# A change to a kernel

A Trainium2 kernel in Tile. Each change is traced through the code before it is run; then its result is given, and at the end why.

## The reference

~~~python
import math
import jax, jax.numpy as jnp
from jax import lax
import numpy as np
D_MODEL = 1024
BATCH = 1
SEQ = 1024
DEPTH = 2
N_A_LAYERS = DEPTH // 2
N_B_LAYERS = DEPTH - N_A_LAYERS
A_HEADS = 8
A_HEAD_DIM = D_MODEL // A_HEADS // 2
B_HEADS = 16
B_HEAD_DIM = D_MODEL // B_HEADS
D_FF = 2816
CONV_WIDTH = 3
N_BUCKETS = 32
MAX_DISTANCE = 128
Q_BLOCK = 128
RMS_EPS = 1e-6
SUBLN_EPS = 1e-5
NEG_INF = -1e30
kernel_name = "yoco_diffattn_fox_convffn"
def rms_norm(x, gain, eps=RMS_EPS):
    xf = x.astype(jnp.float32)
    y = xf * lax.rsqrt(jnp.mean(xf * xf, axis=-1, keepdims=True) + eps)
    return (y * gain.astype(jnp.float32)).astype(x.dtype)
def t5_bucket(dist):
    max_exact = N_BUCKETS // 2
    d = jnp.maximum(dist, 0)
    log_ratio = jnp.log(jnp.maximum(d, 1).astype(jnp.float32) / max_exact) / math.log(MAX_DISTANCE / max_exact)
    large = jnp.minimum(max_exact + (log_ratio * (N_BUCKETS - max_exact)).astype(jnp.int32), N_BUCKETS - 1)
    return jnp.where(d < max_exact, d, large)
def lambda_init_fn(layer_idx):
    return 0.8 - 0.6 * math.exp(-0.3 * layer_idx)
def diff_attention(x, w_qkv, w_o, lam_q1, lam_k1, lam_q2, lam_k2, subln_g, rel_bias, lambda_init):
    B, S, _ = x.shape
    qkv = x @ w_qkv
    nq = 2 * A_HEADS * A_HEAD_DIM
    q, k, v = jnp.split(qkv, [nq, 2 * nq], axis=-1)
    q = q.reshape(B, S, A_HEADS, 2, A_HEAD_DIM).astype(jnp.float32) * (A_HEAD_DIM ** -0.5)
    k = k.reshape(B, S, A_HEADS, 2, A_HEAD_DIM).astype(jnp.float32)
    v = v.reshape(B, S, A_HEADS, 2 * A_HEAD_DIM).astype(jnp.float32)
    lam = (jnp.exp(jnp.sum(lam_q1.astype(jnp.float32) * lam_k1.astype(jnp.float32)))
           - jnp.exp(jnp.sum(lam_q2.astype(jnp.float32) * lam_k2.astype(jnp.float32)))
           + lambda_init)
    outs = []
    for i in range(S // Q_BLOCK):
        q0 = i * Q_BLOCK
        k_end = q0 + Q_BLOCK
        dist = jnp.arange(q0, k_end)[:, None] - jnp.arange(k_end)[None, :]
        bias = jnp.moveaxis(rel_bias[t5_bucket(dist)].astype(jnp.float32), -1, 0)
        logits = jnp.einsum('bqhcd,bkhcd->bchqk', q[:, q0:k_end], k[:, :k_end]) + bias[None, None]
        logits = jnp.where(dist >= 0, logits, NEG_INF)
        p = jax.nn.softmax(logits, axis=-1)
        attn = p[:, 0] - lam * p[:, 1]
        outs.append(jnp.einsum('bhqk,bkhe->bqhe', attn, v[:, :k_end]))
    o = jnp.concatenate(outs, axis=1)
    o = rms_norm(o, subln_g, SUBLN_EPS) * (1.0 - lambda_init)
    return o.reshape(B, S, A_HEADS * 2 * A_HEAD_DIM).astype(x.dtype) @ w_o
def shared_kv(h, kv_norm, w_kvf, b_f):
    B, S, _ = h.shape
    kvf = rms_norm(h, kv_norm) @ w_kvf
    k, v, f_logit = jnp.split(kvf, [B_HEADS * B_HEAD_DIM, 2 * B_HEADS * B_HEAD_DIM], axis=-1)
    k = k.reshape(B, S, B_HEADS, B_HEAD_DIM).astype(jnp.float32)
    v = v.reshape(B, S, B_HEADS, B_HEAD_DIM).astype(jnp.float32)
    log_f = jax.nn.log_sigmoid(f_logit.astype(jnp.float32) + b_f.astype(jnp.float32))
    c = jnp.cumsum(log_f, axis=1)
    return k, v, jnp.transpose(c, (0, 2, 1))
def forgetting_attention(x, w_q, w_o, k, v, c):
    B, S, _ = x.shape
    q = (x @ w_q).reshape(B, S, B_HEADS, B_HEAD_DIM).astype(jnp.float32) * (B_HEAD_DIM ** -0.5)
    outs = []
    for i in range(S // Q_BLOCK):
        q0 = i * Q_BLOCK
        k_end = q0 + Q_BLOCK
        dist = jnp.arange(q0, k_end)[:, None] - jnp.arange(k_end)[None, :]
        decay = c[:, :, q0:k_end, None] - c[:, :, None, :k_end]
        logits = jnp.einsum('bqhd,bkhd->bhqk', q[:, q0:k_end], k[:, :k_end]) + decay
        logits = jnp.where(dist >= 0, logits, NEG_INF)
        p = jax.nn.softmax(logits, axis=-1)
        outs.append(jnp.einsum('bhqk,bkhd->bqhd', p, v[:, :k_end]))
    o = jnp.concatenate(outs, axis=1)
    return o.reshape(B, S, B_HEADS * B_HEAD_DIM).astype(x.dtype) @ w_o
def conv_ffn(x, w_in, conv_w, conv_b, w_out):
    u = x @ w_in
    u = lax.conv_general_dilated(u, conv_w[:, None, :].astype(u.dtype), window_strides=(1,),
                                 padding=[(CONV_WIDTH - 1, 0)],
                                 dimension_numbers=('NWC', 'WIO', 'NWC'),
                                 feature_group_count=2 * D_FF) + conv_b
    gate, val = jnp.split(u, 2, axis=-1)
    return (jax.nn.gelu(gate) * val) @ w_out
def setup_inputs(seed: int = 0) -> dict:
    key = jax.random.key(seed)
    ks = iter(jax.random.split(key, 32))
    nrm = lambda shape, s: jax.random.normal(next(ks), shape, jnp.float32) * s
    gain = lambda shape: 1.0 + nrm(shape, 0.05)
    D, F = D_MODEL, D_FF
    return {
        "x": nrm((BATCH, SEQ, D), 1.0),
        "rel_bias": nrm((N_BUCKETS, A_HEADS), 0.2),
        "a_norm_pre": gain((N_A_LAYERS, D)),
        "a_norm_post": gain((N_A_LAYERS, D)),
        "a_w_qkv": nrm((N_A_LAYERS, D, 3 * 2 * A_HEADS * A_HEAD_DIM), D ** -0.5),
        "a_lam_q1": nrm((N_A_LAYERS, A_HEAD_DIM), 0.1),
        "a_lam_k1": nrm((N_A_LAYERS, A_HEAD_DIM), 0.1),
        "a_lam_q2": nrm((N_A_LAYERS, A_HEAD_DIM), 0.1),
        "a_lam_k2": nrm((N_A_LAYERS, A_HEAD_DIM), 0.1),
        "a_subln": gain((N_A_LAYERS, 2 * A_HEAD_DIM)),
        "a_w_o": nrm((N_A_LAYERS, 2 * A_HEADS * A_HEAD_DIM, D), D ** -0.5),
        "kv_norm": gain((D,)),
        "w_kvf": jnp.concatenate([nrm((D, 2 * B_HEADS * B_HEAD_DIM), D ** -0.5),
                                  nrm((D, B_HEADS), 0.1 * D ** -0.5)], axis=-1),
        "b_f": 3.0 + nrm((B_HEADS,), 0.1),
        "b_norm_pre": gain((N_B_LAYERS, D)),
        "b_norm_post": gain((N_B_LAYERS, D)),
        "b_w_q": nrm((N_B_LAYERS, D, B_HEADS * B_HEAD_DIM), D ** -0.5),
        "b_w_o": nrm((N_B_LAYERS, B_HEADS * B_HEAD_DIM, D), D ** -0.5),
        "ffn_norm_pre": gain((DEPTH, D)),
        "ffn_norm_post": gain((DEPTH, D)),
        "ffn_w_in": nrm((DEPTH, D, 2 * F), D ** -0.5),
        "ffn_conv_w": nrm((DEPTH, CONV_WIDTH, 2 * F), CONV_WIDTH ** -0.5),
        "ffn_conv_b": nrm((DEPTH, 2 * F), 0.02),
        "ffn_w_out": nrm((DEPTH, F, D), F ** -0.5),
    }
def reference(x, rel_bias, a_norm_pre, a_norm_post, a_w_qkv, a_lam_q1, a_lam_k1, a_lam_q2, a_lam_k2,
              a_subln, a_w_o, kv_norm, w_kvf, b_f, b_norm_pre, b_norm_post, b_w_q, b_w_o,
              ffn_norm_pre, ffn_norm_post, ffn_w_in, ffn_conv_w, ffn_conv_b, ffn_w_out):
    h = x
    for l in range(DEPTH):
        if l < N_A_LAYERS:
            a = diff_attention(rms_norm(h, a_norm_pre[l]), a_w_qkv[l], a_w_o[l],
                               a_lam_q1[l], a_lam_k1[l], a_lam_q2[l], a_lam_k2[l],
                               a_subln[l], rel_bias, lambda_init_fn(l))
            h = h + rms_norm(a, a_norm_post[l])
        else:
            if l == N_A_LAYERS:
                k_sh, v_sh, c_sh = shared_kv(h, kv_norm, w_kvf, b_f)
            j = l - N_A_LAYERS
            a = forgetting_attention(rms_norm(h, b_norm_pre[j]), b_w_q[j], b_w_o[j], k_sh, v_sh, c_sh)
            h = h + rms_norm(a, b_norm_post[j])
        f = conv_ffn(rms_norm(h, ffn_norm_pre[l]), ffn_w_in[l], ffn_conv_w[l], ffn_conv_b[l], ffn_w_out[l])
        h = h + rms_norm(f, ffn_norm_post[l])
    return h
_drawn_inputs = setup_inputs
def setup_inputs(seed=0):
    import zlib
    import numpy as np
    out = dict(_drawn_inputs(seed))
    spreads = {}
    factors = {'a_lam_q1': 8.0, 'b_norm_pre': 3.897}
    for name, (base, spread) in spreads.items():
        noise = np.random.default_rng([zlib.crc32(name.encode()), seed]).standard_normal(out[name].shape)
        drawn = base * np.exp(spread * noise) if base else spread * noise
        out[name] = __import__('jax').numpy.asarray(drawn.astype(out[name].dtype))
    for name, factor in factors.items():
        out[name] = (out[name] * factor).astype(out[name].dtype)
    return out
~~~

## The kernel

This version passes the check below. Parts that the changes do not touch are left out, as marked.

~~~python
import math
from contextlib import ExitStack
import concourse.bass as bass
import concourse.tile as tile
from concourse import mybir
from concourse._compat import with_exitstack
F32 = mybir.dt.float32
F32R = mybir.dt.float32r
BF16 = mybir.dt.bfloat16
AF = mybir.ActivationFunctionType
ALU = mybir.AluOpType
P = 128
D = 1024
S = 1024
NB = S // P
HALF = 512
HA = 8
HB = 16
FF = 2816
NJ = FF // P
EPS = 1e-6
SUB_EPS = 1e-5
LAM0 = 0.8 - 0.6 * math.exp(0.0)
NBUF = {"x": 16, "wr": 2, "w": 8, "t": 28}
class Weights:
    def __init__(self, k, reqs):
        self.k, self.reqs = k, reqs
        self.used = self.loaded = self.split = self.gains = 0
        self.raw, self.done = {}, {}
    def load(self, n):
        while self.loaded < min(n, len(self.reqs)):
            ap, gain, shape = self.reqs[self.loaded]
            size = shape[0] * shape[1]
            t = self.k.tile("wr", tag="wr")
            self.k.nc.sync.dma_start(out=t[:, :size], in_=ap)
            self.raw[self.loaded] = t
            self.loaded += 1
            self.gained(self.loaded - 1)
    def gained(self, n):
        while self.gains < n:
            _, gain, shape = self.reqs[self.gains]
            if gain is not None:
                v = self.raw[self.gains][:, :shape[0] * shape[1]].rearrange("p (a b) -> p a b", a=shape[0])
                self.k.nc.gpsimd.tensor_tensor(
                    out=v, in0=v, in1=gain.unsqueeze(2).to_broadcast([P, shape[0], shape[1]]), op=ALU.mult
                )
            self.gains += 1
    def coming(self):
        if self.used < len(self.reqs):
            self.make(self.used + (2 if self.reqs[self.used][2][0] == 4 else 1))
    def make(self, n):
        self.load(n)
        self.gained(min(n, len(self.reqs)))
        while self.split < min(n, len(self.reqs)):
# ... lines 55 to 58 left out
            hi, lo = (self.k.tile(n, F32R, tag="x" if len(shape) == 3 else "w") for n in ("wh", "wl"))
# ... lines 60 to 66 left out
    def next(self, ahead=0, far=2):
        i = self.used
        self.used += 1
        self.make(i + 1)
        self.load(i + 1 + far)
        self.make(i + 1 + ahead)
        return self.done.pop(i)
class Kernel:
    def __init__(self, tc, ctx, a, out):
        self.tc, self.nc, self.a, self.out = tc, tc.nc, a, out
        self.const = ctx.enter_context(tc.tile_pool(name="const", bufs=1))
        self.stat = ctx.enter_context(tc.tile_pool(name="stat", bufs=2))
        self.pools = {k: ctx.enter_context(tc.tile_pool(name=k, bufs=n)) for k, n in NBUF.items()}
        self.dram = ctx.enter_context(tc.tile_pool(name="dram", bufs=1, space=bass.MemoryType.DRAM))
        psum = ctx.enter_context(tc.tile_pool(name="ps", bufs=1, space=bass.MemoryType.PSUM))
        self.ps = psum.tile([P, 8 * HALF], F32, name="ps")
        self.n = 0
        self.mlast = [6, 7]
        self.held = None
    def tile(self, name, dt=F32, shape=None, tag="t"):
        self.n += 1
        shape = shape or [P, 4 * (256 + HB) if tag in ("w", "wr") else D]
        return self.pools[tag].tile(shape, dt, tag=tag, name=f"{name}{self.n}")
    def small(self, shape, name, dt=F32):
        return self.const.tile(shape, dt, name=name)
    def bank(self, b, n=HALF):
        return self.ps[:, b * HALF:b * HALF + n]
    def mbank(self, hold=False):
        b = next(b for b in self.mlast if b != self.held)
        self.used_bank(b)
        if hold:
            self.held = b
        return b
    def used_bank(self, b):
        self.mlast.remove(b)
        self.mlast.append(b)
    def setup(self):
        nc, a = self.nc, self.a
        self.gain = self.small([P, 5, 8], "gain")
        self.ident = self.small([P, P], "ident")
        self.mask = self.small([P, P], "mask")
        self.mhalf = self.small([P, 8], "mhalf")
        self.subg = self.small([P, 1], "subg")
        self.cconst = self.small([P, HA], "cconst")
        self.neglam = self.small([P, 1], "neglam")
        nc.vector.memset(self.mhalf, -0.5)
    def setup_more(self):
# ... lines 114 to 117 left out
        lt = self.tile("lam")
        for i, n in enumerate(("lam_q1", "lam_k1", "lam_q2", "lam_k2")):
            nc.sync.dma_start(out=lt[:, i * 64:(i + 1) * 64], in_=a[n].to_broadcast([P, 64]))
        ls = self.stat.tile([P, 4], F32, tag="lam", name="lams")
# ... lines 122 to 132 left out
    def bias_table(self):
# ... lines 134 to 137 left out
        hotr = self.tile("hotr", F32R)
        nc.vector.tensor_copy(out=hotr[0:33, :384], in_=hot[0:33, :384])
        wide = [self.tile("rbw", F32R, [P, HA, P]) for _ in range(2)]
# ... lines 141 to 143 left out
        self.stages = [self.tile("stage") for _ in range(4)]
# ... lines 145 to 153 left out
    def bias_store(self):
        self.rep = self.dram.tile([P, HA * 384], F32, name="rep")
        for q, stage in enumerate(self.stages):
            self.nc.sync.dma_start(out=self.rep[:, q * 768:(q + 1) * 768], in_=stage[:, :768])
        self.stages = None
    def strip(self, h):
        nc = self.nc
        t = self.tile("strip")
        nc.vector.tensor_copy(out=t[:, :768], in_=self.cconst[:, h:h + 1].to_broadcast([P, 768]))
        nc.sync.dma_start(
            out=t[:, 768:], in_=bass.AP(self.rep.tensor, self.rep.offset + 127 + h * 384, [[HA * 384 - 1, P], [1, 256]])
        )
        return t
    def rstd(self, out, ss, n, eps):
        nc = self.nc
        nc.gpsimd.tensor_scalar(out=out, in0=ss, scalar1=1.0 / n, scalar2=eps, op0=ALU.mult, op1=ALU.add)
        nc.gpsimd.tensor_tensor(out=out, in0=out, in1=self.mhalf[:, :out.shape[1]], op=ALU.pow)
    def square(self, src, ss, junk):
        return self.nc.scalar.activation(out=junk, in_=src, func=AF.Square, accum_out=ss)
    def transposes(self, xs, half, kcs, banks, gain):
        nc = self.nc
        for i, kc in enumerate(kcs):
# ... lines 176 to 180 left out
            if half == 0:
                if kc == 0:
                    self.xh, self.xl = [], []
                self.xh.append(self.tile("xh", F32R, tag=self.x_tag))
                self.xl.append(self.tile("xl", F32R, tag=self.x_tag))
# ... lines 186 to 190 left out
            else:
                g = self.gain[:, gain, kc:kc + 1]
                self.turned = nc.scalar.activation(out=hi, in_=self.bank(b), func=AF.Copy, scale=g)
                nc.vector.scalar_tensor_tensor(
                    out=lo, in0=self.bank(b), scalar=g, in1=hi, op0=ALU.mult, op1=ALU.subtract
                )
    def load_post(self, gpost):
        g = self.tile("gpost")
        self.nc.sync.dma_start(out=g, in_=gpost.to_broadcast([P, D]))
        return g
    def sweep_source(self, n):
        nc = self.nc
        half, j = divmod(2 * self.sourced, n)
        self.sourced += 1
        if half > 1:
            return
        for jj in (j, j + 1):
            src = self.source(half, jj)
            s = self.tile("src", F32R, [P, 2, HALF])
            nc.scalar.copy(out=s[:, 0], in_=src)
            nc.vector.tensor_tensor(out=s[:, 1], in0=src, in1=s[:, 0], op=ALU.subtract)
            self.parts.append(s)
# ... lines 213 to 233 left out
    def pump(self):
        if self.later:
            self.later.pop(0)()
    def flush(self):
        while self.later:
            self.later.pop(0)()
    def make_post(self, gpost_ap, h_in, h_out, final):
        nc = self.nc
        g = self.load_post(gpost_ap)
        st = self.stat.tile([P, 8, 4], F32, tag="post", name="post")
# ... lines 244 to 246 left out
        def old(tb):
            if tb < NB and tb not in hold:
                t = self.tile("hold")
                nc.sync.dma_start(out=t, in_=h_in[tb * P:(tb + 1) * P, :])
                hold[tb] = t
        def end(ps):
            tb = NB - 1
            self.flush()
            f, h = self.tile("f"), hold.pop(tb)
            half = [slice(0, HALF), slice(HALF, D)]
            ss, r = st[:, tb, 2:4], st[:, tb, 1:2]
            junk = self.tile("junk")
# ... lines 259 to 269 left out
        def post(tb, ps):
            if final and tb == NB - 1:
                return end(ps)
            f = self.tile("f")
# ... lines 274 to 290 left out
                    def third():
                        nc.vector.tensor_scalar(out=f, in0=h, scalar1=st[:, tb, 3:4], scalar2=None, op0=ALU.mult)
                        self.xs[tb] = f
# ... lines 294 to 296 left out
    def early(self, gain, t, banks=(0, 2, 4)):
        b0, b1, b2 = banks
        if t == 1:
            self.transposes([self.xs[i] for i in range(4)], 0, (0, 1), (b0, b0 + 1), gain)
        if t == 2:
            self.transposes([self.xs[i] for i in range(4)], 0, (2, 3), (b1, b1 + 1), gain)
        if t == 3:
            self.flush()
            self.transposes([self.xs[i] for i in range(4)], 0, (4, 5, 6, 7), (b2, b2 + 1, b0, b0 + 1), gain)
            self.second_half = lambda banks: self.transposes(
                [self.xs[i] for i in range(4, 8)], 1, range(8), banks, gain
            )
    def sweeps_begin(self, source, n, gpost, h_in, h_out, final):
        self.source, self.sourced, self.parts = source, 0, []
        self.sweep_post = self.make_post(gpost, h_in, h_out, final)
        self.sweep_source(n)
    def sweeps(self, n, gain, final):
        self.sweep(n, 0, self.sweep_post)
        self.x_tag = "x"
        self.sweep(n, 1, self.sweep_post, None if final else lambda t: self.early(gain, t))
        self.flush()
    def output_plan(self, gpost, h_in, h_out, gain, n, per):
# ... lines 319 to 321 left out
        def begin():
            self.mlast = [4, 5]
            o["post"] = self.make_post(gpost, h_in, h_out, False)
        def weight():
            o["w"].append(self.w.next(far=1))
        at = lambda step, *f: self.todo.setdefault(step, []).extend(f)
        first = n - per
        at(first, begin)
        for k in range(8):
            at(first + k * per // 8, weight)
        for tb in range(4):
            at(first + per // 4, lambda tb=tb: self.out_load(tb, 0, 6))
        eng = nc.gpsimd if per == NB else nc.vector
        at(first + 3 * per // 8, lambda: self.out_split(0, 0, 6, eng))
        for j in range(6):
            at(first + (3 + j) * per // 8, lambda j=j: self.out_mm(0, j, j + 1))
        at(n - 2, *[lambda tb=tb: self.out_load(tb, 6, 7) for tb in range(4)])
        for tb in range(1, 4):
            at(n - 2 + tb, lambda tb=tb: self.out_split(tb, 0, 6, nc.gpsimd))
        at(n + 4, *[lambda tb=tb: self.out_split(tb, 6, 7, nc.vector) for tb in range(4)])
        at(n + 4, *[lambda tb=tb: self.out_mm(tb, 0, 6) for tb in range(1, 4)])
        at(n + 4, *[lambda tb=tb: self.out_mm(tb, 6, 7) for tb in range(4)])
    def out_load(self, tb, c0, c1):
        r = self.out_state["raw"]
        if tb not in r:
            r[tb] = self.tile("oraw", shape=[P, 7, P])
        self.nc.sync.dma_start(
            out=r[tb][:, c0:c1], in_=self.o_dram[c0:c1, :, tb * P:(tb + 1) * P].rearrange("h p t -> p h t")
        )
    def out_split(self, tb, c0, c1, eng):
        nc, s = self.nc, self.out_state
        if tb not in s["part"]:
            s["part"][tb] = tuple(self.tile("o" + n, F32R, [P, 8, P], tag="w") for n in "hl")
        oh, ol = s["part"][tb]
        src = self.o_last[:, tb * P:(tb + 1) * P].unsqueeze(1) if c0 == 7 else s["raw"][tb][:, c0:c1]
        nc.scalar.copy(out=oh[:, c0:c1], in_=src)
        eng.tensor_tensor(out=ol[:, c0:c1], in0=src, in1=oh[:, c0:c1], op=ALU.subtract)
    def out_mm(self, tb, j0, j1):
        nc, s = self.nc, self.out_state
        oh, ol = s["part"][tb]
        b = 2 * ((tb + 3) % 4)
        for j in range(j0, j1):
            wh, wl = s["w"][j]
            for i, (o, wt) in enumerate(((oh, wh), (oh, wl), (ol, wh))):
                for c in range(2):
                    nc.tensor.matmul(
                        self.bank(b + c), o[:, j], wt[:, 0, c * HALF:(c + 1) * HALF],
                        start=j == 0 and i == 0, stop=j == 7 and i == 2,
                    )
# ... lines 371 to 391 left out
    def ffn(self, l, gpost, h_in, h_out, gain, final):
        nc = self.nc
        conv = self.const.tile([P, 2 * NJ, 4], F32, tag="conv", name=f"conv{l}")
        nc.sync.dma_start(out=conv, in_=self.a["conv"][l])
        g_dram = self.dram.tile([2, NJ, P, HALF], F32, name=f"g{l}")
# ... lines 397 to 399 left out
        def weights(j):
            if j == NJ:
                self.w.make(self.w.used + 2)
            if j < NJ and j not in w_t:
                w_t[j] = [self.w.next(far=1), self.w.next(far=2)]
        def sums(j):
            t = [self.tile("ws", F32R, [P, 2, 4, P]) for _ in range(4)]
            op = nc.gpsimd.tensor_tensor
            for i in range(2):
                g, v = w_t[j][0][i], w_t[j][1][i]
                a11, a12, a21, a22 = g[:, 0:4], g[:, 4:8], v[:, 0:4], v[:, 4:8]
                s1, s2, s3, s4 = (x[:, i] for x in t)
                op(out=s1, in0=a21, in1=a22, op=ALU.add)
                op(out=s2, in0=s1, in1=a11, op=ALU.subtract)
                op(out=s3, in0=a11, in1=a21, op=ALU.subtract)
                op(out=s4, in0=a12, in1=s2, op=ALU.subtract)
            s_t[j] = t
        def token_sums(eng, i, kcs):
            x = (self.xh, self.xl)[i]
            for kc in kcs:
                b11, b12 = (x[kc][:, c] for c in toks)
                b21, b22 = (x[kc + 4][:, c] for c in toks)
                t12, t34 = (self.tile("xs", F32R, [P, 2, HALF], tag="x") for _ in range(2))
# ... lines 423 to 429 left out
        def products(j, v, half):
            wh, wl = w_t[j][v]
            b = 4 * (j % 2) + 2 * v + half
            for kc in range(8):
                for i, (w, x) in enumerate(((wh, self.xh), (wh, self.xl), (wl, self.xh))):
                    nc.tensor.matmul(
                        self.bank(b), w[:, kc], x[kc][:, toks[half]], start=kc == 0 and i == 0, stop=kc == 7 and i == 2
                    )
        def winograd(j):
# ... lines 439 to 442 left out
            e = self.tile("e", shape=[P, 2, HALF])
            f = self.tile("f", shape=[P, 2, HALF])
            x = lambda half, k0: ([self.xh[k0 + k][:, toks[half]] for k in range(4)],
                                  [self.xl[k0 + k][:, toks[half]] for k in range(4)])
            sw = lambda n: (s[n - 1][:, 0], s[n - 1][:, 1])
            tw = lambda n: [[t_c[i, k][n - 1] for k in range(4)] for i in range(2)]
            def low(o, w, b, start=False):
                n = 0
                for k in range(4):
                    for i in range(2):
                        nc.tensor.matmul(o, w[i][:, k], b[1 - i][k], start=start and n == 0, stop=n == 7, skip_group_check=not start)
                        n += 1
            def main(o, w, half, start=False):
                for k in range(8):
                    nc.tensor.matmul(
                        o, w[:, k], self.xh[k][:, toks[half]], start=start and k == 0, stop=k == 7,
                        skip_group_check=not start,
                    )
            g = (gh, gl)
            add = lambda out, a, b: nc.vector.tensor_tensor(out=out, in0=a, in1=b, op=ALU.add)
            low(c11, [t[:, 0:4] for t in g], x(0, 0), True)
            nc.scalar.copy(out=e[:, 0], in_=c11)
# ... lines 465 to 483 left out
        def act(j, v):
            ps = self.ps[:, (4 * (j % 2) + 2 * v) * HALF:(4 * (j % 2) + 2 * v) * HALF + S]
            cw = conv[:, 2 * j + v]
            y = self.tile("y")
            nc.scalar.activation(out=y, in_=ps, func=AF.Identity, scale=cw[:, 2:3], bias=cw[:, 3:4])
            for k in (1, 2):
                nc.vector.scalar_tensor_tensor(
# ... lines 491 to 502 left out
        def source(half, j):
            for jj in (j - j % 2, j - j % 2 + 2, j - j % 2 + 4):
                k = (half, jj) if jj < NJ else (half + 1, jj - NJ)
                if k[0] < 2 and k not in loaded:
                    loaded[k] = self.tile("g", shape=[P, 2, HALF])
                    nc.sync.dma_start(
                        out=loaded[k], in_=g_dram[k[0], k[1]:k[1] + 2].rearrange("j p c -> p j c")
                    )
            t = loaded[half, j - j % 2]
            return t[:, j % 2]
# ... lines 513 to 538 left out
    def qk_pieces(self, unit):
# ... lines 540 to 542 left out
        def piece(which, half, part):
# ... lines 544 to 561 left out
            if half == 0 and which == "q":
                made["QS"] = [self.tile("qs", F32R) for _ in range(2)]
            elif half == 0:
                made["KH"] = [self.tile("kh", F32R) for _ in range(2)]
                made["KL"] = self.tile("kl", F32R)
# ... lines 567 to 591 left out
            if half == 1:
                made.pop("w" + which)
        return {(which, half): [lambda which=which, half=half, part=part: piece(which, half, part) for part in (0, 1)]
                for which in "qk" for half in (0, 1)}
    def v_pieces(self, pair, layer_b):
# ... lines 597 to 601 left out
        def piece(tb):
            if tb == 0:
                made["w"] = [self.w.next(), self.w.next()]
                made["V"] = [self.tile("v", F32R) for _ in range(4)]
                if gates:
                    made["f"] = self.tile("f", shape=[P, NB, HB])
# ... lines 608 to 639 left out
            if tb == 7:
                made.pop("w")
                if gates:
                    self.forget_gates(made.pop("f"))
        return [lambda tb=tb: piece(tb) for tb in range(NB)]
    def sbank(self, i):
        n = 1 if i < 4 else 2
        b = self.sring + self.sring % n
        self.sring = (b + n) % 4
        return b % 4
    def scores(self, made, c, i, b):
        nc = self.nc
        w = P * (i + 1)
        up = slice(c * 64, c * 64 + 64)
        first = min(512, max(256, w)) if w != 640 else 384
        start = b * HALF + (HALF - first if w > HALF else 0)
        for n0, n1 in ((0, first), (first, w)) if w > HALF else ((0, first),):
            o = self.ps[:, start + n0:start + n1]
            q = slice(i * P, (i + 1) * P)
            nc.tensor.matmul(o, made["QS"][c][:, q], made["KH"][c][:, n0:n1], start=True, stop=False)
            nc.tensor.matmul(o, made["QS"][c][up, q], made["KL"][up, n0:n1], start=False, stop=True)
        return self.ps[:, start:start + w]
    def softmax(self, s, t, other, w, mn, l):
        nc = self.nc
        nc.vector.tensor_tensor_reduce(
            out=t[:, :w], in0=s, in1=other, scale=1.0, scalar=3e38, op0=ALU.add, op1=ALU.min, accum_out=mn
        )
        nc.scalar.activation(out=t[:, :w], in_=t[:, :w], func=AF.Exp, scale=-1.0, bias=mn, accum_out=l)
    def turn(self, p, i, pt):
        nc = self.nc
        col = (i % 2) * P
        for j0 in range(0, i + 1, 4):
            n = min(4, i + 1 - j0)
            self.trot = (self.trot + 1) % 2
            b = 4 + self.trot
            for j in range(n):
                nc.tensor.transpose(
                    self.ps[:, b * HALF + j * P:b * HALF + (j + 1) * P], p[:, (j0 + j) * P:(j0 + j + 1) * P], self.ident
                )
            sg = j0 // 4
            if (0, sg) not in pt:
                pt[0, sg] = self.tile("pth", F32R, [P, 4, 256])
                pt[1, sg] = self.tile("ptl", F32R, [P, 4, 256])
            src = self.bank(b, n * P).rearrange("p (j q) -> p j q", j=n)
            hi, lo = (pt[x, sg][:, 0:n, col:col + P] for x in (0, 1))
            with self.tc.high_priority(50):
                nc.scalar.copy(out=hi, in_=src)
                nc.vector.tensor_tensor(out=lo, in0=src, in1=hi, op=ALU.subtract)
        if i % 2 == 0:
            j = i + 1
            for x in (0, 1):
                nc.gpsimd.tensor_scalar(
                    out=pt[x, j // 4][:, j % 4, 0:P], in0=self.ident, scalar1=0.0, scalar2=1.0,
                    op0=ALU.mult, op1=ALU.mult,
                )
    def row(self, cols, where):
        self.nc.sync.dma_start(out=where.rearrange("a (t p) -> p (a t)", p=P), in_=cols)
    def start_pieces(self, layer_b):
        v = self.v_pieces(0, layer_b)
        qk = self.qk_pieces(0)
        if not layer_b:
            with self.tc.issue_after(self.squared.ins):
                v[0]()
            with self.tc.issue_after(self.turned.ins):
                self.norm_second()
        for t in range(0 if layer_b else 1, 4):
            v[t]()
        for which in "qk":
            for f in qk[which, 0]:
                f()
        self.second_half((0, 1, 2, 3, 4, 5))
        for t in range(4, 8):
            v[t]()
        for which in "qk":
            for f in qk[which, 1]:
                f()
    def plan(self, n_steps, start, layer_b):
        out = {}
        last = -1
        per = n_steps // 4
        pre = 4 if layer_b else 0
        for p in range(4):
            f = []
            for u in (2 * p + 1, 2 * p + 2):
                if u < 8:
                    f.append((u, None))
            if p < 3:
                f.append((None, p + 1))
            for i in range(8 * len(f)):
                u, v = f[i // 8]
                k = 24 * p + i
                if k < pre:
                    step = -1
                elif k < 72:
                    step = start + (k - pre) * 3 * per // (72 - pre)
                else:
                    step = 3 * per + (k - 72) * per // 16
                last = max(last, step)
                out.setdefault(last, []).append((u, v, i % 8))
        made = {}
        def emit(step):
            for u, v, i in out.get(step, []):
                if (u, v) not in made:
                    if u is None:
                        made[u, v] = self.v_pieces(v, layer_b)
                    else:
                        qk = self.qk_pieces(u)
                        made[u, v] = [x for which in "qk" for half in (0, 1) for x in qk[which, half]]
                made[u, v][i]()
        return emit
    def go(self, n_steps, start, layer_b, front, turn, pv):
        fill = self.plan(n_steps, start, layer_b)
        fill(-1)
        n = 0
        while n < n_steps + 3 or any(k >= n for k in self.todo):
            self.step = n
            front(n)
            due = 0 <= n - 3 < n_steps and n % 2 == 0
            if layer_b and due:
                pv(n - 3)
            if 0 <= n - 2 < n_steps:
                turn(n - 2)
            if not layer_b and due:
                pv(n - 3)
            fill(n)
            for f in self.todo.pop(n, []):
                f()
            n += 1
    def after(self, steps, f):
        self.todo.setdefault(self.step + steps, []).append(f)
    def attention_a(self, h1):
        a = self.a
        self.units, self.values = {}, {}
        self.trot = self.sring = 0
        self.o_dram = self.dram.tile([HA, P, S], F32, name="o_a")
        self.r_dram = self.dram.tile([HA, S], F32, name="r_a")
        self.start_pieces(False)
        with self.tc.issue_after(self.loaded.ins), self.tc.issue_after(self.scaled.ins):
            self.setup_more()
        self.strips = {0: self.strip(0)}
        self.state = {}
        self.output_plan(a["a_norm_post"], a["x"], h1, 1, HA * NB, NB)
        self.go(HA * NB, 2, False, self.a_front, self.a_turn, self.a_pv)
    def a_front(self, n):
        if 0 <= n - 1 < HA * NB:
            self.a_combine(n - 1)
        if n >= HA * NB:
            return
        u, i = divmod(n, NB)
        w = P * (i + 1)
        if i == 0:
            self.state[u] = {"st": self.stat.tile([P, 6, 8], F32, tag="sta", name="sta"), "strip": self.strips.pop(u), "p": {}}
        if i == 6 and u + 1 < HA:
            self.strips[u + 1] = self.strip(u + 1)
        s = self.state[u]
        st = s["st"]
        p = []
        for c in range(2):
            sc = self.scores(self.units[u], c, i, self.sbank(i))
            t = self.tile("p")
            self.softmax(sc, t, s["strip"][:, S - w:], w, st[:, 2 + c, i:i + 1], st[:, c, i:i + 1])
            p.append(t)
        s["p"][i] = p
        if i == NB - 1:
            self.units.pop(u)
            s.pop("strip")
    def a_combine(self, n):
        nc = self.nc
        u, i = divmod(n, NB)
        s = self.state[u]
        w = P * (i + 1)
        st = s["st"]
        p0, p1 = s["p"][i]
        r = st[:, 4, i:i + 1]
        nc.vector.reciprocal(out=r, in_=st[:, 1, i:i + 1])
        nc.vector.scalar_tensor_tensor(
            out=r, in0=r, scalar=self.neglam, in1=st[:, 0, i:i + 1], op0=ALU.mult, op1=ALU.mult
        )
        nc.vector.scalar_tensor_tensor(out=p0[:, :w], in0=p1[:, :w], scalar=r, in1=p0[:, :w], op0=ALU.mult, op1=ALU.add)
        s["p"][i] = p0
    def a_turn(self, n):
        u, i = divmod(n, NB)
        s = self.state[u]
        if i % 2 == 0:
            s["pt", i // 2] = {}
        self.turn(s["p"].pop(i), i, s["pt", i // 2])
    def a_pv(self, n):
        nc = self.nc
        u, i = divmod(n, NB)
        s = self.state[u]
        g = i // 2
        if g == 0:
            s["o"] = self.tile("o")
        b = self.mbank()
        o = self.bank(b, 256)
        v = self.values[u // 2]["V"]
        for j in range(2 * g + 2):
            c = (j % 4) * 256 + (u % 2) * P
            vh, vl = v[j // 4][:, c:c + P], v[2 + j // 4][:, c:c + P]
            ph, pl = s["pt", g][0, j // 4][:, j % 4], s["pt", g][1, j // 4][:, j % 4]
            for k, (x, y) in enumerate(((vh, ph), (vh, pl), (vl, ph))):
                nc.tensor.matmul(o, x, y, start=j == 0 and k == 0, stop=j == 2 * g + 1 and k == 2)
        nc.scalar.copy(out=s["o"][:, g * 256:(g + 1) * 256], in_=o)
        s.pop(("pt", g))
        if g == 3:
            if u % 2 == 1:
                self.values.pop(u // 2)
            self.after(1, lambda: self.a_norm(u))
    def a_norm(self, u):
        nc = self.nc
        s = self.state[u]
        st, sq = s["st"], self.tile("sq")
        for half in (0, 1):
            b = self.mbank()
            for t in range(4):
                k = 4 * half + t
                nc.tensor.transpose(
                    self.ps[:, b * HALF + t * P:b * HALF + (t + 1) * P], s["o"][:, k * P:(k + 1) * P], self.ident
                )
            nc.scalar.activation(out=sq[:, half * HALF:(half + 1) * HALF], in_=self.bank(b), func=AF.Square)
        nc.vector.reduce_sum(out=st[:, 4], in_=sq.rearrange("p (t d) -> p t d", t=NB), axis=mybir.AxisListType.X)
        nc.vector.scalar_tensor_tensor(
            out=st[:, 2], in0=st[:, 0], scalar=SUB_EPS, in1=st[:, 0], op0=ALU.mult, op1=ALU.mult
        )
        nc.vector.scalar_tensor_tensor(
            out=st[:, 2], in0=st[:, 4], scalar=1.0 / P, in1=st[:, 2], op0=ALU.mult, op1=ALU.add
        )
        nc.gpsimd.tensor_tensor(out=st[:, 3], in0=st[:, 2], in1=self.mhalf, op=ALU.pow)
        self.row(st[:, 3], self.r_dram[u:u + 1, :])
        r = self.tile("r")
        nc.sync.dma_start(out=r, in_=self.r_dram[u:u + 1, :].to_broadcast([P, S]))
        def scale():
            o = s.pop("o")
            nc.vector.scalar_tensor_tensor(out=o, in0=o, scalar=self.subg, in1=r, op0=ALU.mult, op1=ALU.mult)
            if u == HA - 1:
                self.o_last = o
            else:
                nc.sync.dma_start(out=self.o_dram[u], in_=o)
            self.state.pop(u)
        self.after(2, scale)
    def forget_gates(self, f):
        nc, a = self.nc, self.a
        n = NB * HB
        t = self.tile("fg", shape=[P, 8, n])
        z, e, u, l, q, c, bf = (t[:, i] for i in range(7))
        tri = self.tile("tri")
        nc.sync.dma_start(out=tri[:, :256], in_=a["tri"])
        nc.sync.dma_start(out=bf[:, :HB], in_=a["b_f"].to_broadcast([P, HB]))
        by = lambda x: x.rearrange("p (t h) -> p t h", h=HB)
        nc.vector.tensor_tensor(out=by(z), in0=f, in1=bf[:, :HB].unsqueeze(1).to_broadcast([P, NB, HB]), op=ALU.add)
        nc.vector.scalar_tensor_tensor(out=e, in0=z, scalar=-1.0, in1=z, op0=ALU.mult, op1=ALU.max)
        nc.scalar.activation(out=e, in_=e, func=AF.Exp, scale=-1.0)
        nc.vector.tensor_scalar(out=u, in0=e, scalar1=1.0, scalar2=None, op0=ALU.add)
        nc.scalar.activation(out=l, in_=u, func=AF.Ln)
        nc.vector.scalar_tensor_tensor(out=e, in0=u, scalar=-1.0, in1=e, op0=ALU.add, op1=ALU.subtract)
        nc.vector.reciprocal(out=u, in_=u)
        nc.vector.tensor_tensor(out=e, in0=e, in1=u, op=ALU.mult)
        nc.vector.tensor_tensor(out=l, in0=e, in1=l, op=ALU.subtract)
        nc.vector.scalar_tensor_tensor(out=l, in0=z, scalar=0.0, in1=l, op0=ALU.min, op1=ALU.add)
        nc.vector.memset(q[:, :HB], 0.0)
        for tb in range(1, NB):
            nc.vector.tensor_tensor(
                out=q[:, tb * HB:(tb + 1) * HB], in0=q[:, (tb - 1) * HB:tb * HB], in1=l[:, (tb - 1) * HB:tb * HB],
                op=ALU.add,
            )
        self.gates_later = lambda: self.gates_sum(t, tri)
    def gates_sum(self, t, tri):
        nc = self.nc
        n = NB * HB
        z, e, u, l, q, c, bf = (t[:, i] for i in range(7))
        o = self.bank(4, n)
        nc.tensor.matmul(o, tri[:, 0:P], l, start=True, stop=False)
        nc.tensor.matmul(o, tri[:, P:2 * P], q, start=False, stop=True)
        self.ccol = self.small([P, NB, HB], "ccol")
        nc.vector.tensor_copy(out=self.ccol.rearrange("p t h -> p (t h)"), in_=o)
        self.ncol = self.small([P, NB, HB], "ncol")
        nc.vector.tensor_scalar(out=self.ncol, in0=self.ccol, scalar1=-1.0, scalar2=None, op0=ALU.mult)
        nc.tensor.transpose(self.bank(5, P), self.ccol.rearrange("p t h -> p (t h)"), self.ident)
        nc.vector.tensor_copy(out=c, in_=self.bank(5, P))
        self.c_dram = self.dram.tile([HB, S], F32, name="c")
        nc.sync.dma_start(out=self.c_dram.rearrange("h (t p) -> t h p", p=P), in_=c)
    def crow(self, h):
        t = self.tile("crow")
        self.nc.sync.dma_start(out=t, in_=self.c_dram[h:h + 1, :].to_broadcast([P, S]))
        return t
    def attention_b(self, h2, h3):
        a = self.a
        self.units, self.values = {}, {}
        self.trot = self.sring = 0
        self.o_dram = self.dram.tile([HB // 2, P, S], F32, name="o_b")
        self.r_dram = self.dram.tile([HB, S], F32, name="r_b")
        self.start_pieces(True)
        self.gates_later()
        self.crows = {0: self.crow(0)}
        self.state = {}
        self.output_plan(a["b_norm_post"], h2, h3, 2, HB * NB, 2 * NB)
        self.go(HB * NB, 2, True, self.b_front, self.b_turn, self.b_pv)
    def b_front(self, n):
        nc = self.nc
        if n >= HB * NB:
            return
        h, i = divmod(n, NB)
        u, c = divmod(h, 2)
        w = P * (i + 1)
        if i == 0:
            if c == 0:
                self.state[u] = {"p": {}}
            self.state[u]["st", c] = self.stat.tile([P, 3, 8], F32, tag="stb", name="stb")
            self.state[u]["crow"] = self.crows.pop(h)
        if i == 4 and h + 1 < HB:
            self.crows[h + 1] = self.crow(h + 1)
        s = self.state[u]
        st = s["st", c]
        t = self.tile("p")
        ct = self.ccol[:, i, h:h + 1]
        if i > 0 and h >= HB - 2:
            nc.scalar.activation(
                out=t[:, :w - P], in_=s["crow"][:, :w - P], func=AF.Identity, bias=self.ncol[:, i, h:h + 1]
            )
        elif i > 0:
            nc.vector.tensor_scalar(
                out=t[:, :w - P], in0=s["crow"][:, :w - P], scalar1=ct, scalar2=None, op0=ALU.subtract
            )
        nc.vector.scalar_tensor_tensor(
            out=t[:, w - P:w], in0=s["crow"][:, w - P:w], scalar=ct, in1=self.mask, op0=ALU.subtract, op1=ALU.add
        )
        sc = self.scores(self.units[u], c, i, self.sbank(i))
        self.softmax(sc, t, t[:, :w], w, st[:, 1, i:i + 1], st[:, 0, i:i + 1])
        s["p"][c, i] = t
        if i == NB - 1:
            s.pop("crow")
            if c == 1:
                self.units.pop(u)
    def b_turn(self, n):
        h, i = divmod(n, NB)
        s = self.state[h // 2]
        if i % 2 == 0:
            s["pt", i // 2] = {}
        self.turn(s["p"].pop((h % 2, i)), i, s["pt", i // 2])
    def b_pv(self, n):
        nc = self.nc
        h, i = divmod(n, NB)
        u, c = divmod(h, 2)
        g = i // 2
        s = self.state[u]
        if g == 0 and c == 0:
            s["o"] = self.tile("o")
        b = self.mbank()
        o = self.bank(b, 256)
        v = self.values[u // 2]["V"]
        hh = 2 * (u % 2) + c
        for j in range(2 * g + 2):
            vv = v[j // 2][:, (j % 2) * 512 + hh * P:(j % 2) * 512 + (hh + 1) * P]
            for k in range(2):
                nc.tensor.matmul(
                    o, vv, s["pt", g][k, j // 4][:, j % 4], start=j == 0 and k == 0, stop=j == 2 * g + 1 and k == 1
                )
        out = s["o"][c * 64:c * 64 + 64, g * 256:(g + 1) * 256]
        t = self.tile("lo")
        nc.scalar.copy(out=t[0:64, :256], in_=o[64:128])
        nc.vector.tensor_tensor(out=out, in0=o[0:64], in1=t[0:64, :256], op=ALU.add)
        s.pop(("pt", g))
        if g == 3:
            st = s.pop(("st", c))
            nc.vector.reciprocal(out=st[:, 2], in_=st[:, 0])
            self.row(st[:, 2], self.r_dram[h:h + 1, :])
            if c == 1:
                if u % 2 == 1:
                    self.values.pop(u // 2)
                self.after(1, lambda: self.b_scale(u))
    def b_scale(self, u):
        nc = self.nc
        r = self.tile("r")
        for c in range(2):
            h = 2 * u + c
            nc.sync.dma_start(out=r[c * 64:c * 64 + 64], in_=self.r_dram[h:h + 1, :].to_broadcast([64, S]))
        def scale():
            o = self.state.pop(u)["o"]
            nc.vector.tensor_tensor(out=o, in0=o, in1=r, op=ALU.mult)
            if u == HB // 2 - 1:
                self.o_last = o
            else:
                nc.sync.dma_start(out=self.o_dram[u], in_=o)
        self.after(2, scale)
    def requests(self):
        a = self.a
        whole = (8, P)
        kvg, bg = self.gain[:, 3], self.gain[:, 4]
        r = []
        def qk(w, base, u, gain_q, gain_k):
            r.append((w["q"][u], gain_q, whole))
            r.append((w["k"][u], gain_k, whole))
        def v(t, p, gain):
            for c in range(2):
                g = None if gain is None else gain[:, 4 * c:4 * c + 4]
                r.append((t[2 * p + c], g, (4, 256)))
        def attention(q, k, vt, gq, gk, forget):
            w = {"q": q, "k": k}
            if forget is None:
                v(vt, 0, gk)
            else:
                for c in range(2):
                    r.append((forget[c], gk[:, 4 * c:4 * c + 4], (4, 256 + HB)))
            qk(w, 0, 0, gq, gk)
            for p in range(4):
                for u in (2 * p + 1, 2 * p + 2):
                    if u < 8:
                        qk(w, 0, u, gq, gk)
                if p < 3:
                    v(vt, p + 1, gk)
        def out(w, shared):
            for j in range(8):
                r.append((w[j], None, (1, D, 1 if shared and j % 2 == 0 else 0)))
        def ffn(l):
            for j in range(NJ):
                for g in range(2):
                    r.append((a["ffn_in"][l, 2 * j + g], None, whole))
            for _ in range(2):
                for j in range(NJ):
                    r.append((a["ffn_out"][l, j], None, (1, D)))
        attention(a["a_q"], a["a_k"], a["a_v"], None, None, None)
        out(a["a_o"], False)
        ffn(0)
        attention(a["b_q"], a["b_k"], a["b_v"], bg, kvg, a["b_fg"])
        out(a["b_o"], True)
        ffn(1)
        return r
    def first(self):
        nc, a = self.nc, self.a
        st = self.stat.tile([P, 8, 4], F32, tag="post", name="first")
        self.xs = {}
        self.x_tag = "x"
        self.w = Weights(self, self.requests())
        raw = {}
        def load(tb):
            raw[tb] = self.tile("xraw")
            return nc.sync.dma_start(out=raw[tb], in_=a["x"][tb * P:(tb + 1) * P, :])
        def norm(tbs):
            for tb in tbs:
                last = self.square(raw[tb], st[:, tb, 0:1], self.tile("junk"))
                self.rstd(st[:, tb, 1:2], st[:, tb, 0:1], D, EPS)
            for tb in tbs:
                t = raw[tb]
                self.scaled = nc.vector.tensor_scalar(out=t, in0=t, scalar1=st[:, tb, 1:2], scalar2=None, op0=ALU.mult)
                self.xs[tb] = t
            return last
        self.rb = self.tile("rb")
        self.hot = self.tile("hot")
# ... lines 1088 to 1102 left out
        def second(banks):
            self.transposes([self.xs[i] for i in range(4, 8)], 1, range(8), banks, 0)
        self.norm_second = lambda: norm(range(4, 8))
        self.second_half = second
    def run(self):
# ... lines 1108 to 1110 left out
        h1 = self.dram.tile([S, D], F32, name="h1")
        h2 = self.dram.tile([S, D], F32, name="h2")
        h3 = self.dram.tile([S, D], F32, name="h3")
# ... lines 1114 to 1120 left out
def trunk_kernel(ctx: ExitStack, tc: tile.TileContext, a, out):
    Kernel(tc, ctx, a, out).run()
def _onehot(np):
    t = np.zeros((33, 384), np.float32)
    for n in range(384):
        d = 255 - n
        if d < 0:
            t[32, n] = 1e30
        elif d < 16:
            t[d, n] = 1.0
        else:
            t[min(16 + int(math.log(d / 16) / math.log(8) * 16 + 1e-9), 31), n] = 1.0
    return t
def _tiles(np, w, width, parts):
    n = w.shape[1] // width
    t = w.reshape(parts, 8 // parts, 128, n, width).transpose(3, 0, 2, 1, 4)
    return np.ascontiguousarray(t.reshape(n * parts, 128, (8 // parts) * width))
def _layout(np, x):
    col = lambda v: v.reshape(8, 128).T
    qkv, kvf, w_in = x["a_w_qkv"][0], x["w_kvf"], x["ffn_w_in"]
    i = np.arange(128)
# ... lines 1142 to 1169 left out
def kernel(**inputs):
# ... lines 1171 to 1178 left out
    for name, a in laid.items():
        arrays[f"in_{name}_dram"] = a
        args[name] = nc.dram_tensor(f"in_{name}_dram", a.shape, _mybir.dt.from_np(a.dtype), kind="ExternalInput").ap()
    out = nc.dram_tensor("out_0_dram", (1024, 1024), _mybir.dt.float32, kind="ExternalOutput").ap()
# ... lines 1183 to 1187 left out
~~~

## The check

Each version is built for the chip and then run in the instruction-level simulator with its race detector on. The run must end, and the outputs must be finite and agree with the reference within bounds. A version can fail by a data race, a semaphore race, a deadlock, NaN or inf, wrong values, a read of memory that it has not written, or a refusal by the build. The simulator fills memory that was never written with NaN and refuses most reads of bytes that still belong to an earlier tile. Tile gives a tile its slot at its first write; tiles of one tag take their slots in the order in which the code first writes them, while other ready work may be reordered; a deadlock over slots is found when the kernel is built.

## Change 1, to the kernel above

~~~diff
--- before.py
+++ after.py
@@ -844,7 +844,7 @@
         if g == 3:
             if u % 2 == 1:
                 self.values.pop(u // 2)
-            self.after(1, lambda: self.a_norm(u))
+            self.after(2, lambda: self.a_norm(u))
     def a_norm(self, u):
         nc = self.nc
         s = self.state[u]
~~~

### Trace

1. The diff has one hunk, at the end of `a_pv`: `self.after(1, ...a_norm(u))` becomes `self.after(2, ...)`. It moves `a_norm(u)`, and the `scale()` that it queues with `self.after(2, scale)`, one step later. Touched are the `mbank()` banks, `r_dram[u]`, `o_dram[u]`, `o_last`, the tag `t` tiles `o`, `sq`, `r`, and the stat tile `sta`. No shape or index changes.

2. Step numbers. `go` calls `a_pv(n - 3)` when n is even, and g == 3 needs n - 3 = 8u + 7, so n = 8u + 10. The old steps were `a_norm` 8u+11 and `scale` 8u+13; the new ones are 8u+12 and 8u+14. Unit 0: 12 and 14. Unit 3: 36 and 38. Unit 6: 60 and 62. Unit 7: 68 and 70.

3. Is a middle unit's statistics tile still alive? `sta` has two buffers. Unit u+2 first writes its tile at step 8u+16, and unit u's last use of `st` is in `a_norm` at 8u+12. `self.state.pop(u)` comes at 8u+14. Nothing is pulled away early.

4. Does the loop still reach step 70? `while n < n_steps + 3 or any(k >= n for k in self.todo)` continues past 67 while entries remain: 68 runs `a_norm(7)`, which queues 70, and 70 then sets `o_last`. The loop itself drops nothing.

5. Who reads `o_dram`, and when? `output_plan(..., HA * NB, NB)` gives n = 64, per = 8, first = 56. `out_load(tb, 0, 6)` sits at 56 + 2 = 58. Unit 5's store is now at step 54, so slices 0 to 5 are written in time.

6. `at(n - 2, ... out_load(tb, 6, 7))` sits at step 62 and reads `self.o_dram[6:7]`. The old store for unit 6 was at step 61, ahead of it. The new store is also at 62. Which comes first in that list? `output_plan` runs before `go`, so the four loads are already in `todo[62]`. `scale` is appended by `setdefault(step, []).extend`-style `append` at step 60. `for f in self.todo.pop(n, [])` runs the list in order: four loads, then `dma_start(out=self.o_dram[u], in_=o)`.

7. Could Tile reorder the store ahead of the loads? Dependencies follow trace order, so the later store is a write after read and waits for the loads. No other printed line writes `o_dram[6]`. The tile is `[HA, P, S]` in a DRAM pool, first written for unit 0, and slice 6 has no earlier content. The loads therefore fetch bytes nobody wrote, which the simulator holds as NaN.

8. Where do those bytes go? `oraw[tb][:, 6:7]` for tb 0..3 is read by `out_split(tb, 6, 7, nc.vector)` at step 68: a ScalarE copy into `oh`, then a subtract into `ol`. `out_mm(tb, 6, 7)` multiplies them into every output bank. NaN times any weight stays NaN, so all of h1 would be affected.

9. Unit 7 has its own clash. `at(n + 4, ...)` is step 68, and its list is ahead of the appended `a_norm(7)`. `out_mm(3, ...)` uses b = 2 * ((3 + 3) % 4) = 4, banks 4 and 5, opened with `start=j == 0` and not stopped until j == 7. `begin` set `self.mlast = [4, 5]`, so `a_norm(7)` then transposes 512 columns into each of banks 4 and 5. The Trainium skill's PSUM page says that a start-flagged write clears the bank's bits and overwrites, so token block 3's partial sums for j 0 to 6 are lost. The closing j == 7 matmuls are in `output_rest`, which is left out. Formerly `a_norm(7)` ran at 67, before the banks were opened.

10. Ranking. Both faults are fixed by trace order, so no schedule avoids them. The read of `o_dram[6]` is met first, at step 62, and brings NaN through `out_split` into the projection. On a chip the bank overwrite at 68 would give finite wrong values by itself. Tile orders these accesses, so no race is expected. The forecast is NaN on the way, with a report phrased as an unwritten read as the nearest alternative.

Verdict before the run: it produces NaN or inf (chance of passing: 2 in 100).

### Result

The version produced NaN or inf.

~~~text
NonfiniteError: o_a_250 has 16384 nan elements, 100%
~~~

## Trying a fix

Steps 6 and 7 found this: `o_a_250` is `self.o_dram`, and its 16384 elements are 128 × 128, one `out_load(tb, 6, 7)` slice, unwritten at 100%. The repair must place these loads after step 62's store, and the `n + 4` work after `a_norm(7)`, for step 9.

~~~diff
--- before.py
+++ after.py
@@ -336,10 +336,10 @@
         for j in range(6):
             at(first + (3 + j) * per // 8, lambda j=j: self.out_mm(0, j, j + 1))
-        at(n - 2, *[lambda tb=tb: self.out_load(tb, 6, 7) for tb in range(4)])
+        at(n - 1, *[lambda tb=tb: self.out_load(tb, 6, 7) for tb in range(4)])
         for tb in range(1, 4):
             at(n - 2 + tb, lambda tb=tb: self.out_split(tb, 0, 6, nc.gpsimd))
-        at(n + 4, *[lambda tb=tb: self.out_split(tb, 6, 7, nc.vector) for tb in range(4)])
-        at(n + 4, *[lambda tb=tb: self.out_mm(tb, 0, 6) for tb in range(1, 4)])
-        at(n + 4, *[lambda tb=tb: self.out_mm(tb, 6, 7) for tb in range(4)])
+        at(n + 5, *[lambda tb=tb: self.out_split(tb, 6, 7, nc.vector) for tb in range(4)])
+        at(n + 5, *[lambda tb=tb: self.out_mm(tb, 0, 6) for tb in range(1, 4)])
+        at(n + 5, *[lambda tb=tb: self.out_mm(tb, 6, 7) for tb in range(4)])
     def out_load(self, tb, c0, c1):
         r = self.out_state["raw"]
~~~

Unit 6 now stores at 62 and is loaded at 63; `a_norm(7)` uses banks 4 and 5 at 68, the products open them at 69, and `o_last` follows at 70. Layer B loads at 127, long after its store at 117, and at 133 its preset products still precede `scale`. No tile or bank is added, and the tail keeps its old order. The risk left is a dependence on step numbers in left-out lines, so a pass is likely. Chance of passing: 93 in 100.

The patched version passed the check.

The run confirms that the two moves together clear the message; it was not run on a chip. The patch cures the fault and keeps the later `a_norm`. Neither move was tested alone, so the bank clash at 68 remains a reading of the code. The shared `output_plan` also moves layer B's loads and products one step, which that layer did not need. Setting `self.after(1, scale)` would put unit 6's store at 61, but leave step 68 as it was.

## Why change 1 failed

The rule comes from the code: `go` runs the list `todo[n]` in order, and `output_plan` fills that list before `go` starts, so on an equal step the prequeued work comes first. Before the change, `after(1, ...)` put unit 6's store at 61 and `a_norm(7)` at 67, each a step ahead of that work.

A chip would be harmed as well: the program order is wrong, so the four loads of slice 6 would fetch whatever the DRAM held before the store (not run).

The trace in hindsight. The forecast was right, for the right cause. Step 6 decided it, and the step numbers of steps 2, 5 and 6 hold.

Step 8 overreaches with "all of h1 would be affected": the printed early loads cover tb 0 to 3, so four of the eight token blocks; the loads of the other four are not among the printed lines. The run stopped on the `o_a` contents, so the spread through `out_split` was not shown.

Step 9's second fault follows from the printed lines but no run showed it. The patched version lacks it: `a_norm(7)` stays at 68 and the products move to 69. The result settles the doubt between NaN and an unwritten read as NaN.

To carry over. When a change delays a callback in a step-indexed schedule, recompute the step of every store it makes and compare it with prequeued readers, counting list order when both fall on one step. Check the same way which banks the prequeued work has opened by then.
